# A change to a kernel

A Trainium2 kernel in Tile for eight cores. Each change is traced through the code before it is run; then its result is given, and at the end why.

## The inputs

From the reference program:

~~~python
D_MODEL = 1024
BATCH = 1
SEQ = 512
DEPTH = 2
N_EVEN = (DEPTH + 1) // 2
N_ODD = DEPTH // 2
EPS = 1e-6
GLA_HEADS = 4
GLA_DK = 64
GLA_DV = 128
GLA_RANK = 16
GLA_TAU = 16.0
GLA_CHUNK = 64
GLA_QK = GLA_HEADS * GLA_DK
GLA_V = GLA_HEADS * GLA_DV
SWA_HEADS = 8
SWA_KV_HEADS = 2
SWA_HEAD_DIM = 64
SWA_GROUP = SWA_HEADS // SWA_KV_HEADS
WINDOW = 128
SWA_BLOCK = 128
SWA_Q = SWA_HEADS * SWA_HEAD_DIM
SWA_KV = SWA_KV_HEADS * SWA_HEAD_DIM
N_BUCKETS = 32
MAX_DISTANCE = 128
IN_SPLITS = (GLA_QK, GLA_QK, GLA_V, GLA_V, GLA_RANK, SWA_Q, SWA_KV, SWA_KV)
IN_COLS = GLA_QK + GLA_QK + GLA_V + GLA_V + GLA_RANK + SWA_Q + SWA_KV + SWA_KV
MIX_OUT = GLA_V + SWA_Q
POOL_WINDOWS = (2, 4, 8, 16)
POOL_GROUP = D_MODEL // 4
D_FF = 4 * D_MODEL
kernel_name = "hybrid_gla_swa_pool_adaln"
_drawn_inputs = setup_float32
def setup_float32(seed: int = 0) -> dict:
    key = jax.random.key(0)
    ks = jax.random.split(key, 17)
    f32 = jnp.float32
    nrm = lambda k, s: jax.random.normal(k, s, f32)
    return {
        "x": nrm(ks[0], (BATCH, SEQ, D_MODEL)),
        "c": nrm(ks[1], (BATCH, D_MODEL)),
        "norm_w": 1.0 + 0.05 * nrm(ks[2], (DEPTH, 2, D_MODEL)),
        "ada_w": nrm(ks[3], (DEPTH, 2, D_MODEL, 3 * D_MODEL)) * (0.5 * D_MODEL ** -0.5),
        "ada_b": 0.01 * nrm(ks[4], (DEPTH, 2, 3 * D_MODEL)),
        "attn_w_in": nrm(ks[5], (N_EVEN, D_MODEL, IN_COLS)) * D_MODEL ** -0.5,
        "gla_w_gate": nrm(ks[6], (N_EVEN, GLA_RANK, GLA_QK)) * GLA_RANK ** -0.5,
        "gla_b_gate": 0.1 * nrm(ks[7], (N_EVEN, GLA_QK)),
        "gla_norm_w": 1.0 + 0.05 * nrm(ks[8], (N_EVEN, GLA_DV)),
        "attn_sinks": 0.5 * nrm(ks[9], (N_EVEN, SWA_HEADS)),
        "attn_w_out": nrm(ks[10], (N_EVEN, MIX_OUT, D_MODEL)) * MIX_OUT ** -0.5,
        "rel_bias": 0.5 * nrm(ks[11], (N_BUCKETS, SWA_HEADS)),
        "pool_w": nrm(ks[12], (N_ODD, 4, POOL_GROUP, POOL_GROUP)) * POOL_GROUP ** -0.5,
        "pool_scale": 1.0 + 0.1 * nrm(ks[13], (N_ODD, D_MODEL)),
        "mlp_w1": nrm(ks[14], (DEPTH, D_MODEL, D_FF)) * D_MODEL ** -0.5,
        "mlp_w2": nrm(ks[15], (DEPTH, D_FF, D_MODEL)) * D_FF ** -0.5,
        "final_norm_w": 1.0 + 0.05 * nrm(ks[16], (D_MODEL,)),
    }
def setup_float32(seed=0):
    import zlib
    import numpy as np
    out = dict(_drawn_inputs(seed))
    spreads = {}
    factors = {'gla_b_gate': 7.136,
     'gla_norm_w': 7.063,
     'attn_sinks': 8.0,
     'rel_bias': 2.931,
     'pool_scale': 3.237}
    for name, (base, spread) in spreads.items():
        noise = np.random.default_rng([zlib.crc32(name.encode()), seed]).standard_normal(out[name].shape)
        drawn = base * np.exp(spread * noise) if base else spread * noise
        out[name] = __import__('jax').numpy.asarray(drawn.astype(out[name].dtype))
    for name, factor in factors.items():
        out[name] = (out[name] * factor).astype(out[name].dtype)
    return out
def setup_inputs():
    return {k: jnp.asarray(v).astype(jnp.bfloat16) for k, v in setup_float32(0).items()}
~~~

## The kernel

This version passes the check below. Parts that the changes do not touch are left out, as marked.

~~~python
import numpy as np
import ml_dtypes
import concourse.bass as bass
from concourse import mybir
A = mybir.AluOpType
AF = mybir.ActivationFunctionType
AX = mybir.AxisListType
BF = mybir.dt.bfloat16
F32 = mybir.dt.float32
U16 = mybir.dt.uint16
ALL = [list(range(8))]
EIGHT = ("core_a", "core_b", "hbm")
NH = 2
T = 256
NB = 2
NCH = 4
TS = 32
HALO = 16
W = TS + HALO
EPS = 1e-6
NEG = -1e30
def input_shard_spec():
    return {
        "ada_w": (None, None, None, EIGHT),
        "ada_b": (None, None, EIGHT),
        "attn_sinks": (None, EIGHT),
        "rel_bias": (None, EIGHT),
        "attn_w_out": (None, None, EIGHT),
        "mlp_w1": (None, None, EIGHT),
        "mlp_w2": (None, EIGHT, None),
    }
def _t5_bucket(dist):
    d = np.maximum(dist, 1).astype(np.float64)
    large = 16 + (np.log(d / 16) / np.log(128 / 16) * 16).astype(np.int32)
    large = np.minimum(large, 31)
    return np.where(dist < 16, dist, large).astype(np.int32)
# ... lines 37 to 59 left out
def kernel(tc, ins, outs):
# ... lines 61 to 63 left out
    V, S, G, PE, SP = nc.vector, nc.scalar, nc.gpsimd, nc.tensor, nc.sync
# ... lines 65 to 67 left out
    ET = mybir.EngineType
    with tc.manual_schedule(engines={ET.PE, ET.Activation, ET.DVE}), \
            tc.sbuf_pool(name="sb", bufs=1) as sb, tc.sbuf_pool(name="wk", bufs=2) as wk, \
            tc.psum_pool(name="pa", bufs=2) as pa, tc.psum_pool(name="ps", bufs=6) as ps:
        def bank(shape, dt=F32, name="bank"):
            return ps.tile(shape, dt, name=name, tag="bank")
        def accb(shape, name):
            return pa.tile(shape, F32, name=name, tag="acc")
        def tl(shape, dt, name, tag=None):
            return sb.tile(shape, dt, name=name, tag=tag or name)
        share = {"L1": "lg", "rs1": "og", "x4": "pr", "fin": "osq", "xq4": "xq", "x3b": "U"}
        def wt(shape, dt, name):
            return wk.tile(shape, dt, name=name, tag=share.get(name, name))
        def after(inst, dep):
            if dep is not None:
                tc.add_manual_dep(inst.ins, dep.ins.name, mybir.DependencyInfo(mybir.DependencyClass.Sync, mybir.DependencyReason.DATA), reason="pace")
            return inst
        def ld(dst, src, dep=None, q=None):
            return after((q or SP).dma_start(out=dst, in_=src), dep)
        def col(ap):
            return ap.rearrange("(p o) -> p o", o=1)
# ... lines 89 to 91 left out
        ld(tab[:], tab_d[:, :], q=S)
        ident, oh, msk = tab[:, 0:128], tab[0:33, 128:512], tab[:, 512:712]
        vec = tl([44, 128], BF, "vec")
        ld(vec[32:44, :], ins["ada_b"].rearrange("l s (j p) -> (l s j) p", p=128), q=S)
        ld(vec[0:32, :], ins["norm_w"].rearrange("l s (k p) -> (l s k) p", p=128), q=S)
        xs = tl([128, 4, 1024], BF, "xs", "bigA")
        xv = ins["x"][0].rearrange("(n p) d -> p n d", p=128)
        ld(xs[:, 0:2], xv[:, 0:2])
# ... lines 100 to 134 left out
        V.memset(bandA[:, 0, 0:128], NEG)
        def warm(n):
            wb = bank([128, 512], name="warm")
            for _ in range(n):
                PE.matmul(wb[:], lhsT=ident, rhs=tab[:, 0:512], start=True, stop=True)
        def allgather(dst, src, pat, stream):
            with tc.collective(replica_groups=ALL, shared_outs=[dst], sems=1, stream=stream) as cc:
                n = cc.remote_dma_broadcast_einops(dst, src, remote_sem=cc.sems[0], repeat=pat)
                cc.wait_inc(cc.sems[0], n, acquire=[dst])
        ce = tl([128, 8], F32, "ce")
        S.activation(out=ce[:], in_=c_sb[:], func=AF.Exp, scale=-1.0)
# ... lines 146 to 151 left out
        def load_vecT():
            nonlocal vecT
            vecT_p = bank([128, 44], BF, "vecT_p")
            PE.transpose(vecT_p[:], vec[:], ident[0:44, 0:44])
            vecT = tl([128, 60], F32, "vecT")
            V.tensor_copy(vecT[:, 0:44], vecT_p[:])
# ... lines 158 to 161 left out
        def gemv(idx, name):
            n = len(idx)
            p = bank([128, 3 * n], F32, "gemv_p")
            for a, i in enumerate(idx):
                for j in range(3):
                    for k in range(8):
                        PE.matmul(p[:, 3 * a + j:3 * a + j + 1], lhsT=ada[i][:, k, j * 128:(j + 1) * 128],
                                  rhs=sc[:, k:k + 1], start=(k == 0), stop=(k == 7))
            snd = tl([128, 3 * n], F32, "snd" + name)
            dep = V.tensor_tensor(out=snd[:], in0=p[:], in1=vecT[:, 32 + 3 * idx[0]:32 + 3 * idx[0] + 3 * n], op=A.add)
            rcv = tl([128, 8, 3 * n], F32, "rcv" + name)
            allgather(rcv[:], snd[:], "R p f -> S p R f", "m")
            def finish():
                for a, i in enumerate(idx):
                    m = tl([128, 24], F32, f"mod{i}")
                    V.tensor_copy(m[:].rearrange("p (r j) -> p r j", j=3), rcv[:, :, 3 * a:3 * a + 3])
                    mods[i] = m
                    av = tl([128, 8], F32, f"A{i}")
                    V.scalar_tensor_tensor(out=av[:], in0=m[:, 8:16], scalar=1.0, in1=vecT[:, 8 * i:8 * i + 8], op0=A.add, op1=A.mult)
                    Avec[i] = av
            return dep, finish
        ssq = tl([128, 4], F32, "ssq")
        rst0 = tl([128, 4], F32, "rst0")
        bst = tl([128, 2, 2, 6], F32, "bst")
        lst0 = tl([128, 4], F32, "lst0")
        xn = tl([128, 4, 1024], BF, "xn", "bigB")
        xT = [bank([128, 2, 512], BF, "xT_p") for _ in range(4)]
        wl_p = bank([128, 128], BF, "wlrT_p")
        PE.transpose(wl_p[:], wlr[:].rearrange("p k r -> p (k r)"), ident)
        ext = tl([1, 384], BF, "ext")
        band_ld = lambda: ld(bandA[:, 1, :], bass.AP(ext.tensor, ext[:].offset, [list(ext[:].ap[0]), [1, 128], [1, 256]]), q=G)
        def stats(n2):
            a, b = (0, 1) if n2 == 0 else (3, 2)
            junk = tl([128, 1024], BF, "junk", "sg")
            S.activation(out=junk[:], in_=xs[:, a, :], func=AF.Square, scale=1.0 / 32, accum_out=ssq[:, a:a + 1])
            for q in range(2):
                V.bn_stats(out=bst[:, n2, q, :], in_=xs[:, b, q * 512:(q + 1) * 512])
            mv = tl([128, 2], F32, f"mv{n2}")
            V.bn_aggr(out=mv[:], in_=bst[:, n2])
            V.scalar_tensor_tensor(out=ssq[:, b:b + 1], in0=mv[:, 0:1], scalar=mv[:, 0:1], in1=mv[:, 1:2], op0=A.mult, op1=A.add)
        def rstd(n2):
            sl = slice(2 * n2, 2 * n2 + 2)
            S.activation(out=lst0[:, sl], in_=ssq[:, sl], func=AF.Ln, bias=epst[:, 0:1])
            S.activation(out=rst0[:, sl], in_=lst0[:, sl], func=AF.Exp, scale=-0.5)
        def norm0(n2):
            for n in (2 * n2, 2 * n2 + 1):
                V.tensor_scalar(out=xn[:, n, :], in0=xs[:, n, :], scalar1=rst0[:, n:n + 1], scalar2=None, op0=A.mult)
        def norm(n2):
            for n in (2 * n2, 2 * n2 + 1):
                for k in range(8):
                    PE.transpose(xT[k // 2][:, k % 2, n * 128:(n + 1) * 128], xn[:, n, k * 128:(k + 1) * 128], ident)
        load_vecT()
        ep = bank([1, 384], F32, "ext_p")
        PE.matmul(ep[:], lhsT=rel[:], rhs=oh, start=True, stop=True)
        warm(6)
        stats(0)
        wlrT = tl([128, 128], BF, "wlrT")
        S.copy(wlrT[:], wl_p[:])
        S.copy(ext[:], ep[:])
        band_ld()
        rstd(0)
# ... lines 223 to 227 left out
        norm0(1)
        warm(2)
        norm(1)
        Win = tl([128, 8, 9, 64], BF, "Win", "bigD")
        oth = pid + 1 - (pid % 2) * 2
        for blk, off in ((8, pid * 64 + 1024), (0, h64), (1, pid * 64 + 1552), (2, h64 + 256), (3, (pid // 4) * 64 + 2064),
                         (4, oth * 64 + 512), (5, pid * 64 + 512), (6, (pid // 4) * 64 + 2192)):
            ld(Win[:, :, blk, :], wv[:, :, bass.ds(off, 64)], None if blk == 8 else dep0)
        gnw = tl([128, 1], BF, "gnw")
        ld(gnw[64:128, :], col(ins["gla_norm_w"][0, bass.ds((pid % 2) * 64, 64)]), q=G)
# ... lines 238 to 244 left out
        def ld_ada(i, dep):
            ld(ada[i], ins["ada_w"][i // 2, i % 2].rearrange("(p k) n -> p k n", p=128), dep)
        w1 = [tl([128, 8, 512], BF, f"w1_{l}") for l in range(2)]
        w2 = [tl([128, 4, 1024], BF, f"w2_{l}") for l in range(2)]
        def ld_w1(l, dep):
            ld(w1[l][:], ins["mlp_w1"][l].rearrange("(k p) n -> p k n", p=128), dep)
        def ld_w2(l, dep):
            ld(w2[l][:], ins["mlp_w2"][l].rearrange("(m p) n -> p m n", p=128), dep)
# ... lines 253 to 258 left out
        pw = tl([128, 4, 2, 256], BF, "pw")
        ic = tl([128, NH, 8, TS], BF, "ic")
        ld(pw[:], ins["pool_w"][0].rearrange("g (k p) n -> p g k n", p=128), dep0)
        for hf in range(NH):
            ld(ic[:, hf].rearrange("p c t -> p (c t)"), cnt_d[bass.ds(pid + hf * 8, 1), :].to_broadcast([128, 8 * TS]), dep0)
        wp = bank([128, 8, 64], F32, "wp")
        PE.matmul(wp[:], lhsT=wlrT[:], rhs=bd[:], start=True, stop=True)
        S.copy(Win[:, :, 7, :], wp[:])
        xo = tl([128, 4, 128], BF, "xo")
        G.tensor_copy(xo[:], xs[:, :, bass.ds(pid * 128, 128)])
        warm(3)
        mod0_finish()
        hT = tl([128, 8, 512], BF, "hT", "bigC")
        for k in range(8):
            tp = xT[k // 2][:, k % 2, :]
            if k in (0, 2, 4, 6, 7):
                V.tensor_scalar(out=hT[:, k, :], in0=tp, scalar1=Avec[0][:, k:k + 1], scalar2=mods[0][:, k:k + 1], op0=A.mult, op1=A.add)
            else:
                S.activation(out=hT[:, k, :], in_=tp, func=AF.Identity, scale=Avec[0][:, k:k + 1], bias=mods[0][:, k:k + 1])
        vecT2_p = bank([128, 16], BF, "vecT2_p")
        PE.transpose(vecT2_p[:], vec2[:], ident[0:16, 0:16])
        V.tensor_copy(vecT[:, 44:60], vecT2_p[:])
        bgf = tl([128, 1], F32, "bgf")
# ... lines 282 to 285 left out
        Z = tl([64, 8, 128], F32, "Zst", "Z")
# ... lines 287 to 290 left out
        G.memset(XT1[:, :, 0:HALO], 0.0)
        Uall = tl([128, NH, 8, T], BF, "Uall", "bigE")
        xres = tl([128, 512], BF, "xres")
        tpo = bank([128, 512], BF, "xo_p")
        for n in range(4):
            PE.transpose(tpo[:, n * 128:(n + 1) * 128], xo[:, n, :], ident)
        S.copy(xres[:], tpo[:])
        sps = [accb([128, 2, 256], "s_p") for _ in range(2)]
        p3, p1, p2 = bank([128, 512], name="p3"), bank([128, 512], name="p1"), bank([128, 512], name="p2")
        def proj(p, i):
            for k in range(8):
                PE.matmul(p[:], lhsT=Win[:, k, i:i + 2, :], rhs=hT[:, k, :], start=(k == 0), stop=(k == 7))
        proj(p3, 7)
        ab = tl([128, 512], F32, "abt", "ab")
        S.activation(out=ab[:], in_=p3[:], func=AF.Abs, bias=bgf[:, 0:1])
        S.activation(out=ab[:], in_=ab[:], func=AF.Exp, scale=-1.0)
# ... lines 307 to 309 left out
        S.activation(out=ab[:], in_=ab[:], func=AF.Ln, bias=1.0)
        ls = tl([128, 512], F32, "ls")
        V.tensor_tensor(out=ls[:], in0=mn[:], in1=ab[:], op=A.subtract)
        proj(p1, 0)
        PE.matmul(sps[0][:], lhsT=flip, rhs=bandA[:], start=True, stop=False)
        PE.matmul(sps[1][:], lhsT=flip, rhs=bandA[:, 1:2, :].to_broadcast([128, 2, 256]), start=True, stop=False)
        sq = tl([128, 512], BF, "sq")
        bs, eb, enb = tl([64, 512], F32, "bs"), tl([64, 512], F32, "eb"), tl([64, 512], F32, "enb")
        qt, kt = tl([64, 512], BF, "qt"), tl([64, 512], BF, "kt")
# ... lines 319 to 321 left out
        def scan(h):
            t = slice(h * T, h * T + T)
            V.tensor_tensor_scan(out=bs[:, t], data0=reset[:, t], data1=ls[0:64, t], initial=0.0, op0=A.mult, op1=A.add)
        def exps(h):
            t = slice(h * T, h * T + T)
            S.activation(out=enb[:, t], in_=bs[:, t], func=AF.Exp, scale=-1.0 / 16)
            S.activation(out=eb[:, t], in_=bs[:, t], func=AF.Exp, scale=1.0 / 16)
        def mk_k(h):
            t = slice(h * T, h * T + T)
            V.tensor_tensor(out=kt[:, t], in0=p2[0:64, t], in1=enb[:, t], op=A.mult)
        def mk_q(h):
            t = slice(h * T, h * T + T)
            V.scalar_tensor_tensor(out=qt[:, t], in0=p1[0:64, t], scalar=0.125, in1=eb[:, t], op0=A.mult, op1=A.mult)
            decayed(h)
        def decayed(h):
            n0 = 4 * h + (h == 0)
            n = 4 * h + 4 - n0
            v = lambda t_, o: t_[:, (n0 + o) * 64:(n0 + o + n) * 64].rearrange("p (n c) -> p n c", c=64)
            G.tensor_tensor(out=v(qtd, 0), in0=v(qt, 0), in1=v(eb, -1)[:, :, 63:64].to_broadcast([64, n, 64]), op=A.mult)
        pvs = [None] * 2
        def values(b):
            h, j = b // 2, b % 2
            if j == 0:
                pvs[h] = bank([128, 2, 192], name="pv")
            for k in range(8):
                PE.matmul(pvs[h][:, j, :], lhsT=hT[:, k, b * 128:(b + 1) * 128], rhs=Win[:, k, 4:7, :], start=(k == 0), stop=(k == 7))
            if j == 1:
                S.copy(Vt[:, 2 * h:2 * h + 2, :], pvs[h][:])
        pr, pT, mx, nm, sm, se, den, U, dsb, apb, opb = ([None] * 2 for _ in range(11))
        def scores(h):
            sp_ = sps[h]
            for j in range(2):
                b = 2 * h + j
                lq = sq[64:128, b * 128:(b + 1) * 128]
                if b == 0:
                    PE.matmul(sp_[:, j, 128:256], lhsT=lq, rhs=skT[64:128, 128:256], start=False, stop=False)
                else:
                    PE.matmul(sp_[:, j, :], lhsT=lq, rhs=skT[64:128, b * 128:b * 128 + 256], start=False, stop=(j == 1))
        def smax(h):
            mx[h], nm[h], sm[h], se[h] = (wt([128, 2], F32, n) for n in ("mx", "nm", "sm", "se"))
            V.tensor_reduce(out=mx[h][:], in_=sps[h][:], axis=AX.X, op=A.max)
        def smax2(h):
            V.tensor_scalar(out=nm[h][:], in0=mx[h][:], scalar1=sinkf[:, 0:1], scalar2=-1.0, op0=A.max, op1=A.mult)
        def soft(h):
            pr[h] = wt([128, 2, 256], BF, "pr")
            for j in range(2):
                S.activation(out=pr[h][:, j, :], in_=sps[h][:, j, :], func=AF.Exp, bias=nm[h][:, j:j + 1], accum_out=sm[h][:, j:j + 1])
            S.activation(out=se[h][:], in_=nm[h][:], func=AF.Exp, bias=sinkf[:, 0:1])
        def soft2(h):
            den[h] = wt([128, 2], F32, "den")
            V.tensor_tensor(out=den[h][:], in0=sm[h][:], in1=se[h][:], op=A.add)
            V.reciprocal(out=den[h][:], in_=den[h][:])
            for j in range(2):
                V.tensor_scalar(out=pr[h][:, j, :], in0=pr[h][:, j, :], scalar1=den[h][:, j:j + 1], scalar2=None, op0=A.mult)
        def soft3(h):
            tp = bank([128, 4, 128], BF, "pT_p")
            for j in range(4):
                PE.transpose(tp[:, j, :], pr[h][:, j // 2, (j % 2) * 128:(j % 2) * 128 + 128], ident)
            pT[h] = wt([128, 4, 128], BF, "pT")
            S.copy(pT[h][:], tp[:])
        def swa_out(h):
            U[h] = wt([128, T], BF, "U")
            swo = bank([64, T], name="swo")
            for j in range(2):
                b = 2 * h + j
                o_ = swo[:, j * 128:(j + 1) * 128]
                if b > 0:
                    PE.matmul(o_, lhsT=Vt[:, b - 1, 128:192], rhs=pT[h][:, 2 * j, :], start=True, stop=False)
                PE.matmul(o_, lhsT=Vt[:, b, 128:192], rhs=pT[h][:, 2 * j + 1, :], start=(b == 0), stop=True)
            S.copy(U[h][0:64, :], swo[:])
        ken, abk, obs, ogs, lgs = ([None] * 2 for _ in range(5))
        def k_tr(h):
            kTp = bank([128, 2, 64], BF, "kTp")
            for j in range(2):
                b = 2 * h + j
                PE.transpose(kTp[:, j, :], kt[:, b * 128:(b + 1) * 128], ident[0:64, 0:64])
            ken[h] = wt([128, 2, 64], BF, "ken")
            V.tensor_copy(ken[h][:], kTp[:])
        def a_mm(h):
            abk[h] = bank([128, 6, 64], name="a_p")
            apb[h] = abk[h][:, 0:2, :]
            for n in range(4):
                pp = (n % 2) * 64
                cs = slice(h * T + n * 64, h * T + (n + 1) * 64)
                PE.matmul(apb[h][pp:pp + 64, n // 2, :], lhsT=kt[:, cs], rhs=qt[:, cs], start=True, stop=True)
        def ds_mm(h):
            dso = bank([64, 2, 128], name="ds_p")
            dsb[h] = (abk[h][0:64, 2:6, :].rearrange("p (a b) c -> p a (b c)", a=2), dso)
            for j in range(2):
                b = 2 * h + j
                for o in range(2):
                    PE.matmul(dsb[h][o][:, j, :], lhsT=ken[h][64 * o:64 * o + 64, j, :], rhs=Vt[64 * o:64 * o + 64, b, 0:128], start=True, stop=True)
        def state(g):
            if g == 7:
                return
            h, n = g // 4, g % 4
            d = dsb[h][n % 2][:, n // 2, :]
            if g == 0:
                V.tensor_copy(Z[:, 0, :], d)
            else:
                V.scalar_tensor_tensor(out=Z[:, g, :], in0=Z[:, g - 1, :], scalar=eb[:, g * 64 - 1:g * 64], in1=d, op0=A.mult, op1=A.add)
            G.tensor_copy(stb[:, g + 1, :], Z[:, g, :])
        def amask(h, i):
            pp = 64 * i
            V.copy_predicated(aT[pp:pp + 64, 2 * h:2 * h + 2, pp:pp + 64], mask[pp:pp + 64, :].unsqueeze(1).to_broadcast([64, 2, 64]), apb[h][pp:pp + 64])
        def o_mm(h):
            obs[h] = bank([128, T], name="o_p")
            op = obs[h][:]
            for j in range(2):
                b = 2 * h + j
                PE.matmul(op[:, j * 128:(j + 1) * 128], lhsT=Vt[:, b, 0:128], rhs=aT[:, b, :], start=True, stop=False)
                for i in range(2):
                    n = 2 * b + i
                    if n > 0:
                        PE.matmul(op[:, j * 128 + i * 64:j * 128 + (i + 1) * 64], lhsT=stb[:, n, :], rhs=qtd[:, n * 64:(n + 1) * 64], start=False, stop=(i == 1))
            osq = wt([128, T], BF, "osq")
            S.activation(out=osq[:], in_=op, func=AF.Square)
            return osq
        def o_gate(h):
            ogs[h] = wt([128, T], F32, "og")
            V.tensor_tensor(out=ogs[h][64:128, :], in0=obs[h][64:128, :], in1=gsl[64:128, h * T:h * T + T], op=A.mult)
        def o_rstd(h, osq):
            mb = bank([128, T], name="oms_p")
            PE.matmul(mb[:], lhsT=ones_dv[:], rhs=osq[:], start=True, stop=True)
            lg = lgs[h] = wt([128, T], F32, "lg")
            S.activation(out=lg[64:128, :], in_=mb[64:128, :], func=AF.Ln, bias=epst[64:128, 0:1])
            S.activation(out=lg[64:128, :], in_=lg[64:128, :], func=AF.Exp, scale=-0.5)
        def o_send(h):
            V.tensor_tensor(out=U[h][64:128, :], in0=ogs[h][64:128, :], in1=lgs[h][64:128, :], op=A.mult)
            allgather(Uall[:, h], U[h][:], "R p f -> S p R f", h)
# ... lines 452 to 455 left out
        scan(0)
        S.copy(skT[64:128, 128:640], p2[64:128, :])
        exps(0)
        scan(1)
        S.activation(out=sq[64:128, :], in_=p1[64:128, :], func=AF.Copy, scale=0.125)
        exps(1)
        mk_k(0)
# ... lines 463 to 486 left out
        S.activation(out=sg[64:128, :], in_=ls[64:128, :], func=AF.Exp)
        soft2(0)
        q0 = o_mm(0)
        soft3(0)
        V.scalar_tensor_tensor(out=gsl[64:128, :], in0=p3[64:128, :], scalar=gnf[64:128, 0:1], in1=sg[64:128, :], op0=A.mult, op1=A.mult)
        state(4)
# ... lines 493 to 498 left out
        swa_out(0)
        warm(6)
        o_send(0)
        state(6)
        soft(1)
        gown = tl([128, 1], F32, "gown")
        G.tensor_copy(gown[:], mods[0][:, bass.ds(pid + 16, 1)])
        def run(g):
            for _ in g:
                pass
        rall = tl([8, 512], BF, "rall")
        yo = [None] * 2
        def out_mm(h):
            y = yo[h] = bank([128, T], name="y_p")
            for r in range(8):
                PE.matmul(y[:], lhsT=wout[:, r, :], rhs=Uall[:, h, r, :], start=(r == 0), stop=(r == 7))
            return y
        def outproj(h):
            t0 = h * T
            y = yo[h] or out_mm(h)
            xb = wt([128, T], BF, "x1b")
            V.scalar_tensor_tensor(out=xb[:], in0=y[:], scalar=gown[:, 0:1], in1=xres[:, t0:t0 + T], op0=A.mult, op1=A.add)
            xq = wt([128, T], BF, "xq")
            pace = S.activation(out=xq[:], in_=xb[:], func=AF.Square)
            yield pace
            rp = bank([1, T], name="row_p")
            PE.matmul(rp[:], lhsT=ones_d[:, 0:1], rhs=xq[:], start=True, stop=True)
            rw = wt([1, T], BF, "rw")
            S.copy(rw[:], rp[:])
            xdst = XT1[:, :, HALO + t0:HALO + t0 + T]
            rdst = rall[:, t0:t0 + T]
            with tc.collective(replica_groups=ALL, shared_outs=[xdst, rdst], sems=2, stream=h) as cc:
                n0 = cc.remote_dma_broadcast_einops(xdst, xb[:], remote_sem=cc.sems[0], repeat="R p f -> S p R f")
                n1 = cc.remote_dma_broadcast_einops(rdst, rw[:], remote_sem=cc.sems[1], repeat="R p f -> S (R p) f")
                cc.wait_inc(cc.sems[0], n0, acquire=[xdst])
                cc.wait_inc(cc.sems[1], n1, acquire=[rdst])
        sw = [tl([1, 512], BF, f"sw{l}") for l in range(2)]
        def scale_w1(l, ks=range(8)):
            i = 2 * l + 1
            for k in ks:
                w = w1[l][:, k, :]
                if l == 1 and k >= 6:
                    S.activation(out=w, in_=w, func=AF.Copy, scale=Avec[i][:, k:k + 1])
                else:
                    V.tensor_scalar(out=w, in0=w, scalar1=Avec[i][:, k:k + 1], scalar2=None, op0=A.mult)
        def shift_col(l):
            sh = tl([128, 8], BF, f"shb{l}")
            V.tensor_copy(sh[:], mods[2 * l + 1][:, 0:8])
            return sh
        def shift_row(l, sh):
            if l == 0:
                sp_ = bank([1, 512], name="sw_p")
                for k in range(8):
                    PE.matmul(sp_[:], lhsT=sh[:, k:k + 1], rhs=w1[l][:, k, :], start=(k == 0), stop=(k == 7))
                return sp_
            cp = bank([128, 4], name="swc_p")
            for m in range(4):
# ... lines 556 to 558 left out
            V.tensor_copy(cb[:], cp[:])
            return cb
        def shift_row2(cb):
            sp_ = bank([1, 512], name="sw_p")
            for m in range(4):
                PE.matmul(sp_[:, m * 128:(m + 1) * 128], lhsT=cb[:, m:m + 1], rhs=ident, start=True, stop=True)
            return sp_
        pwp = tl([128, 4, 2, 256], BF, "pwp", "Z")
        def prep_pool0():
            pgate = tl([128, 8], BF, "pgate")
            V.tensor_tensor(out=pgate[:], in0=mods[2][:, 16:24], in1=vecT[:, 52:60], op=A.mult)
            tp_ = bank([8, 128], BF, "pgT_p")
            PE.transpose(tp_[:], pgate[:], ident)
            pgT = tl([8, 128], BF, "pgT")
            S.copy(pgT[:], tp_[:])
            return pgT
        pgb = [None] * 2
        def pool_gate(g2):
            pgb[g2] = bank([128, 2, 256], name="pg_p")
            for c in range(4):
                i = 4 * g2 + c
                PE.matmul(pgb[g2][:, c // 2, (c % 2) * 128:(c % 2) * 128 + 128], lhsT=ident[0:8, i:i + 1].to_broadcast([8, 128]), rhs=dg[:], start=True, stop=True)
        def pool_w(g):
            for k in range(2):
                V.scalar_tensor_tensor(out=pwp[:, g, k, :], in0=pw[:, g, k, :], scalar=Avec[2][:, 2 * g + k:2 * g + k + 1], in1=pgb[g // 2][:, g % 2, :], op0=A.mult, op1=A.mult)
        H = tl([128, NH, 4, T], BF, "H", "ada0")
        P0 = tl([128, NH, 2, 8, 4, W], BF, "P0", "bigD")
        S0 = tl([128, NH, 2, 8, 4, W], BF, "S0", "bigE")
        XT3 = tl([128, NH, 2, 8, 4, TS], BF, "XT3", "bigC")
        RSB = tl([128, NH, 8, 3 * TS], BF, "RSB")
        P1 = tl([128, NH, 2, 8, 4, TS], BF, "P1", "bigA")
        S1 = tl([128, NH, 2, 8, 4, TS], BF, "S1", "bigB")
        OG = tl([128, NH, 8, 256], BF, "OG", "ada123")
        X = [None] * 2
        first_mm = [None, None]
        class Mlp:
            def __init__(self, l, h):
                self.l, self.h, self.z_, self.pre, self.ys = l, h, [None] * 4, [False] * 4, [None] * 8
                t0 = h * T
                if l == 0:
                    self.xr = lambda k: XT1[:, k, HALO + t0:HALO + t0 + T]
                else:
                    self.xr = lambda k: XT3[:, h, k // 4, :, k % 4, :]
                    self.rs = RSB[:, h, :, 0:2 * TS].bitcast(F32)
                    self.std = RSB[0:1, h, :, 2 * TS:3 * TS]
                self.P = (P0 if l == 0 else P1)[:, h]
                self.D = (S0 if l == 0 else S1)[:, h]
            def rank1(self, m, first):
                PE.matmul(self.z_[m][:], lhsT=sw[self.l][:, m * 128:(m + 1) * 128], rhs=self.std, start=first, stop=not first)
            def z(self, *ms, ks=range(8), pre=False):
                l, h = self.l, self.h
                for m in ms:
                    if ks[0] == 0:
                        self.z_[m] = bank([128, T], name="z_p")
                        self.pre[m] = pre
                        if pre:
                            self.rank1(m, True)
                    for k in ks:
                        first_mm[l] = PE.matmul(self.z_[m][:], lhsT=w1[l][:, k, m * 128:(m + 1) * 128], rhs=self.xr(k),
                                                start=(k == 0 and not pre), stop=(k == 7 and pre))
            def stat(self):
                h = self.h
                msp = bank([128, T], name="ms1_p")
                L = wt([128, T], F32, "L1")
                std = wt([1, T], BF, "std1")
                rs = wt([128, T], F32, "rs1")
                PE.matmul(msp[:], lhsT=ones1[0:8, :], rhs=rall[:, h * T:h * T + T], start=True, stop=True)
                S.activation(out=L[:], in_=msp[:], func=AF.Ln, bias=epst[:, 0:1])
                S.activation(out=std[:], in_=L[0:1, :], func=AF.Exp, scale=0.5)
                S.activation(out=rs[:], in_=L[:], func=AF.Exp, scale=-0.5)
                self.rs = rs[:].rearrange("p (s t) -> p s t", t=TS)
                self.std = std[:].rearrange("p (s t) -> p s t", t=TS)
            def ev(self, *ms):
                for m in ms:
                    z = self.z_[m]
                    if not self.pre[m]:
                        self.rank1(m, False)
                    rl = wt([128, T], BF, "rl")
                    V.scalar_tensor_tensor(out=rl[:].rearrange("p (s t) -> p s t", t=TS), in0=z[:].rearrange("p (s t) -> p s t", t=TS),
                                           scalar=0.0, in1=self.rs, op0=A.max, op1=A.mult)
                    S.activation(out=H[:, self.h, m, :], in_=rl[:], func=AF.Square)
            def ymm(self, cs, ms):
                for c in cs:
                    if self.ys[c] is None:
                        self.ys[c] = bank([128, T], name="y_p")
                    for m in ms:
                        PE.matmul(self.ys[c][:], lhsT=w2[self.l][:, m, c * 128:(c + 1) * 128], rhs=H[:, self.h, m, :], start=(m == 0), stop=(m == 3))
            def y(self, *c2s):
                l, h, P = self.l, self.h, self.P
                o = HALO if l == 0 else 0
                gate = mods[2 * l + 1]
                for c2 in c2s:
                    if l == 0 and c2 == 0:
                        if h == 0:
                            G.memset(P[:, :, 0, :, 0:HALO], 0.0)
                        else:
                            G.tensor_copy(P[:, :, 0, :, 0:HALO], P0[:, 0, :, 7, :, TS:W])
                    if c2 == 0:
                        self.ymm(range(2), range(3))
                        self.ymm(range(2), (3,))
                    else:
                        self.ymm((2 * c2, 2 * c2 + 1), range(4))
                    for j in range(2):
                        c = 2 * c2 + j
                        yv = self.ys[c][:].rearrange("p (s t) -> p s t", t=TS)
                        Pc = P[:, c // 4, :, c % 4, o:o + TS]
                        if j == 0:
                            V.tensor_scalar(out=Pc, in0=yv, scalar1=gate[:, 16 + c:17 + c], scalar2=None, op0=A.mult)
                        else:
                            S.activation(out=Pc, in_=yv, func=AF.Copy, scale=gate[:, 16 + c:17 + c])
                    if l == 0 and c2 % 2 == 1:
                        g = c2 // 2
                        (G if g == 0 else V).tensor_copy(P[:, g, 1:8, :, 0:HALO], P[:, g, 0:7, :, TS:W])
            def send(self):
                P, D, h = self.P, self.D, self.h
                dst = [D[:, g] for g in range(2)]
                with tc.collective(replica_groups=ALL, shared_outs=dst, sems=2, stream=h) as cc:
                    ns = [cc.remote_dma_broadcast_einops(dst[g], P[:, g], remote_sem=cc.sems[g], rearrange="R p S c t -> S p R c t") for g in range(2)]
                    for g in range(2):
                        cc.wait_inc(cc.sems[g], ns[g], acquire=[dst[g]])
        def mixer(h):
            t0 = h * T
            xw = wt([128, 8, W], BF, "xw")
            G.tensor_copy(xw[:], XT1[:, :, bass.ds(pid * TS + t0, W)])
            xq = wt([128, 8, W], BF, "xq2")
            x2 = tl([128, 8, TS], F32, f"x2_{h}")
            gs = [slice(4 * g, 4 * g + 4) for g in range(2)]
            xp = [accb([128, 4, W], "X") for _ in range(2)]
            for g in range(2):
                PE.matmul(xp[g][:], lhsT=ident, rhs=xw[:, gs[g]], start=True, stop=False)
                for r in range(8):
                    PE.matmul(xp[g][:], lhsT=ident, rhs=S0[:, h, g, r], start=False, stop=(r == 7))
                S.activation(out=xq[:, gs[g]], in_=xp[g][:], func=AF.Square)
                yield
            msp = bank([128, W], name="ms2_p")
            for c in range(8):
                PE.matmul(msp[:], lhsT=ones_d[:], rhs=xq[:, c, :], start=(c == 0), stop=(c == 7))
            L = wt([128, W], F32, "L2")
# ... lines 697 to 702 left out
            for g in (1, 0):
                S.copy(x2[:, gs[g]], xp[g][:, :, HALO:W])
            yield
            yp = [bank([128, 4, TS], name="yp") for _ in range(2)]
            def pool_mm(g, src, last):
                for c in range(4 * g, 4 * g + 4):
                    for k in range(2):
                        PE.matmul(yp[g][:, c % 4, :], lhsT=pwp[:, c // 2, k, (c % 2) * 128:(c % 2) * 128 + 128], rhs=src(2 * (c // 2) + k),
                                  start=False, stop=(last and k == 1 and c % 4 == 3))
            for g in range(2):
                PE.matmul(yp[g][:], lhsT=zero[:], rhs=ident, start=True, stop=False)
                pool_mm(g, lambda k: xh[:, k, HALO:W], False)
            fin = wt([128, 8, TS], BF, "fin")
            t2, t4, t8 = wt([128, 6, W], BF, "t2"), wt([128, 4, W], BF, "t4"), wt([128, 2, W], BF, "t8")
# ... lines 717 to 732 left out
            for g in range(2):
                pool_mm(g, lambda k: plb[:, k, :], True)
            for g in range(2):
                V.tensor_tensor(out=x3b[:, gs[g]], in0=x2[:, gs[g]], in1=yp[g][:], op=A.subtract)
                S.activation(out=xq3[:, gs[g]], in_=x3b[:, gs[g]], func=AF.Square)
            for g in range(2):
                V.tensor_tensor(out=x3[:, gs[g]], in0=x2[:, gs[g]], in1=yp[g][:], op=A.subtract)
# ... lines 740 to 747 left out
            S.activation(out=r3[:, 2 * TS:3 * TS], in_=L3[:], func=AF.Exp, scale=0.5)
            dst = [XT3[:, h, 0], XT3[:, h, 1], RSB[:, h]]
            src = [x3b[:, gs[0]], x3b[:, gs[1]], r3[:]]
            pat = ["R p c t -> S p R c t"] * 2 + ["R p f -> S p R f"]
            with tc.collective(replica_groups=ALL, shared_outs=dst, sems=3, stream=h) as cc:
                ns = [cc.remote_dma_broadcast_einops(dst[i], src[i], remote_sem=cc.sems[i], repeat=pat[i]) for i in range(3)]
                for i in range(3):
                    cc.wait_inc(cc.sems[i], ns[i], acquire=[dst[i]])
            yield
        def final(h):
            fs = [accb([128, 4, TS], "F") for _ in range(2)]
            x4 = wt([128, 8, TS], F32, "x4")
            xq = wt([128, 8, TS], BF, "xq4")
            xf = wt([128, 8, TS], BF, "xf4")
            for g in range(2):
                gg = slice(4 * g, 4 * g + 4)
                for r in range(8):
                    PE.matmul(fs[g][:], lhsT=ident, rhs=S1[:, h, g, r], start=(r == 0), stop=(r == 7))
                V.tensor_tensor(out=x4[:, gg], in0=fs[g][:], in1=X[h][:, gg], op=A.add)
                S.activation(out=xq[:, gg], in_=x4[:, gg], func=AF.Square)
                V.tensor_tensor(out=xf[:, gg], in0=x4[:, gg], in1=vecT[:, 44 + 4 * g:48 + 4 * g].unsqueeze(2).to_broadcast([128, 4, TS]), op=A.mult)
                yield
            tp = bank([128, 2, 128], BF, "ot_p")
            for j in range(4):
                for i in range(2):
                    PE.transpose(tp[32 * j:32 * j + 32, i, :], xf[:, 2 * j + i, :], ident)
            m4 = bank([128, 1], name="ms4_p")
            for j in range(4):
                for c in range(8):
                    PE.matmul(m4[32 * j:32 * j + 32, :], lhsT=xq[:, c, :], rhs=ones_d[:, 0:1], start=(c == 0), stop=(c == 7))
# ... lines 778 to 780 left out
            ot = wt([128, 256], BF, "ot")
            V.tensor_scalar(out=ot[:], in0=tp[:].rearrange("p a b -> p (a b)"), scalar1=L4[:, 0:1], scalar2=None, op0=A.mult)
            allgather(OG[:, h], ot[:], "R p f -> S p R f", h)
            yield
            for j in range(4):
                (SP if j % 2 == 0 or h == 0 else S).dma_start(
                    out=out[0, h * T:(h + 1) * T, j * 256:(j + 1) * 256].rearrange("(r p) d -> p r d", p=TS), in_=OG[32 * j:32 * j + 32, h])
            yield
        m0A, m0B, m1A, m1B = Mlp(0, 0), Mlp(0, 1), Mlp(1, 0), Mlp(1, 1)
        xA, xB, fA, fB = mixer(0), mixer(1), final(0), final(1)
        mod1_finish()
        sw0_p = shift_row(0, shift_col(0))
        amask(1, 0)
        amask(1, 1)
        soft2(1)
        scale_w1(0, (0, 1, 2, 3))
        o0, o1 = outproj(0), outproj(1)
        out_mm(0)
        q1 = o_mm(1)
        S.copy(sw[0][:], sw0_p[:])
        scale_w1(0, (4, 5))
        o_gate(1)
        next(o0)
        soft3(1)
        run(o0)
        scale_w1(0, (6, 7))
        o_rstd(1, q1)
        swa_out(1)
        o_send(1)
        _, mod2_finish = gemv([2], "c")
        warm(3)
        m0A.z(0, 1)
        m0A.stat()
        pace = next(o1)
        ld_ada(3, pace)
        ld_w1(1, pace)
        m0A.ev(0, 1)
        m0A.z(2, pre=True)
        run(o1)
        mod2_finish()
        m0A.ev(2)
        m0A.z(3, pre=True)
        m0A.ev(3)
        dg = prep_pool0()
        m0A.y(0)
        pool_gate(0)
        pool_w(0)
        m0A.y(1)
        pool_w(1)
        pool_gate(1)
        _, mod3_finish = gemv([3], "d")
        m0A.y(2)
        pool_w(2)
        m0A.y(3)
        m0A.send()
        m0B.stat()
        m0B.z(0)
        ld_w2(1, first_mm[0])
        m0B.z(1)
        m0B.ev(0, 1)
        pool_w(3)
        m0B.z(2, pre=True)
        m0B.ev(2)
        mod3_finish()
        sh1 = shift_col(1)
        m0B.z(3, pre=True)
        m0B.ev(3)
        next(xA)
        next(xA)
        m0B.y(0)
        next(xA)
        m0B.y(1)
        next(xA)
        m0B.y(2)
        next(xA)
        m0B.y(3)
        m0B.send()
        next(xA)
        swc = shift_row(1, sh1)
        scale_w1(1, range(5))
        next(xB)
        sw1_p = shift_row2(swc)
        S.copy(sw[1][:], sw1_p[:])
        next(xB)
        scale_w1(1, range(5, 8))
        m1A.z(0, ks=range(4))
        next(xB)
        m1A.z(0, ks=range(4, 8))
        m1A.z(1)
        next(xB)
        m1A.z(2)
        next(xB)
        m1A.ev(0, 1, 2)
        m1A.z(3, pre=True)
        next(xB)
        m1A.ev(3)
        m1A.y(0, 1, 2, 3)
        m1A.send()
        m1B.z(0)
        m1B.z(1)
        m1B.ev(0, 1)
        m1B.z(2, pre=True)
        m1B.ev(2)
        next(fA)
        next(fA)
        m1B.z(3, pre=True)
        m1B.ev(3)
        m1B.y(0)
        next(fA)
        m1B.y(1)
        run(fA)
        m1B.y(2, 3)
        m1B.send()
        next(fB)
        warm(4)
        run(fB)
~~~

## The check

Each version is built for the chip and then run in the instruction-level simulator with its race detector on. The run must end, and the outputs must be finite and agree with the reference within bounds. A version can fail by a data race, a semaphore race, a deadlock, NaN or inf, wrong values, a read of memory that it has not written, or a refusal by the build. The simulator fills memory that was never written with NaN and refuses most reads of bytes that still belong to an earlier tile. Tile gives a tile its slot at its first write; tiles of one tag take their slots in the order in which the code first writes them, while other ready work may be reordered; a deadlock over slots is found when the kernel is built.

## Change 1, to the kernel above

~~~diff
--- before.py
+++ after.py
@@ -373,12 +373,16 @@
             V.reciprocal(out=den[h][:], in_=den[h][:])
             for j in range(2):
                 V.tensor_scalar(out=pr[h][:, j, :], in0=pr[h][:, j, :], scalar1=den[h][:, j:j + 1], scalar2=None, op0=A.mult)
-        def soft3(h):
-            tp = bank([128, 4, 128], BF, "pT_p")
+        tps = [None] * 2
+        def soft3(h, now=True):
+            tp = tps[h] = bank([128, 4, 128], BF, "pT_p")
             for j in range(4):
                 PE.transpose(tp[:, j, :], pr[h][:, j // 2, (j % 2) * 128:(j % 2) * 128 + 128], ident)
+            if now:
+                soft3b(h)
+        def soft3b(h):
             pT[h] = wt([128, 4, 128], BF, "pT")
-            S.copy(pT[h][:], tp[:])
+            S.copy(pT[h][:], tps[h][:])
         def swa_out(h):
             U[h] = wt([128, T], BF, "U")
             swo = bank([64, T], name="swo")
@@ -424,7 +428,7 @@
         def amask(h, i):
             pp = 64 * i
             V.copy_predicated(aT[pp:pp + 64, 2 * h:2 * h + 2, pp:pp + 64], mask[pp:pp + 64, :].unsqueeze(1).to_broadcast([64, 2, 64]), apb[h][pp:pp + 64])
-        def o_mm(h):
+        def o_mm(h, now=True):
             obs[h] = bank([128, T], name="o_p")
             op = obs[h][:]
             for j in range(2):
@@ -434,9 +438,11 @@
                     n = 2 * b + i
                     if n > 0:
                         PE.matmul(op[:, j * 128 + i * 64:j * 128 + (i + 1) * 64], lhsT=stb[:, n, :], rhs=qtd[:, n * 64:(n + 1) * 64], start=False, stop=(i == 1))
-            osq = wt([128, T], BF, "osq")
-            S.activation(out=osq[:], in_=op, func=AF.Square)
-            return osq
+            def square():
+                osq = wt([128, T], BF, "osq")
+                S.activation(out=osq[:], in_=op, func=AF.Square)
+                return osq
+            return square() if now else square
         def o_gate(h):
             ogs[h] = wt([128, T], F32, "og")
             V.tensor_tensor(out=ogs[h][64:128, :], in0=obs[h][64:128, :], in1=gsl[64:128, h * T:h * T + T], op=A.mult)
@@ -537,7 +543,7 @@
             i = 2 * l + 1
             for k in ks:
                 w = w1[l][:, k, :]
-                if l == 1 and k >= 6:
+                if False:
                     S.activation(out=w, in_=w, func=AF.Copy, scale=Avec[i][:, k:k + 1])
                 else:
                     V.tensor_scalar(out=w, in0=w, scalar1=Avec[i][:, k:k + 1], scalar2=None, op0=A.mult)
@@ -586,14 +592,15 @@
         S0 = tl([128, NH, 2, 8, 4, W], BF, "S0", "bigE")
         XT3 = tl([128, NH, 2, 8, 4, TS], BF, "XT3", "bigC")
         RSB = tl([128, NH, 8, 3 * TS], BF, "RSB")
-        P1 = tl([128, NH, 2, 8, 4, TS], BF, "P1", "bigA")
-        S1 = tl([128, NH, 2, 8, 4, TS], BF, "S1", "bigB")
+        P1 = tl([128, NH, 4, 8, 2, TS], BF, "P1", "bigA")
+        S1 = tl([128, NH, 4, 8, 2, TS], BF, "S1", "bigB")
         OG = tl([128, NH, 8, 256], BF, "OG", "ada123")
         X = [None] * 2
         first_mm = [None, None]
         class Mlp:
             def __init__(self, l, h):
                 self.l, self.h, self.z_, self.pre, self.ys = l, h, [None] * 4, [False] * 4, [None] * 8
+                self.rl = [None] * 4
                 t0 = h * T
                 if l == 0:
                     self.xr = lambda k: XT1[:, k, HALO + t0:HALO + t0 + T]
@@ -628,15 +635,19 @@
                 S.activation(out=rs[:], in_=L[:], func=AF.Exp, scale=-0.5)
                 self.rs = rs[:].rearrange("p (s t) -> p s t", t=TS)
                 self.std = std[:].rearrange("p (s t) -> p s t", t=TS)
-            def ev(self, *ms):
+            def sq(self, *ms):
+                for m in ms:
+                    S.activation(out=H[:, self.h, m, :], in_=self.rl[m][:], func=AF.Square)
+            def ev(self, *ms, act=True):
                 for m in ms:
                     z = self.z_[m]
                     if not self.pre[m]:
                         self.rank1(m, False)
-                    rl = wt([128, T], BF, "rl")
+                    rl = self.rl[m] = wt([128, T], BF, "rl")
                     V.scalar_tensor_tensor(out=rl[:].rearrange("p (s t) -> p s t", t=TS), in0=z[:].rearrange("p (s t) -> p s t", t=TS),
                                            scalar=0.0, in1=self.rs, op0=A.max, op1=A.mult)
-                    S.activation(out=H[:, self.h, m, :], in_=rl[:], func=AF.Square)
+                    if act:
+                        self.sq(m)
             def ymm(self, cs, ms):
                 for c in cs:
                     if self.ys[c] is None:
@@ -661,7 +672,7 @@
                     for j in range(2):
                         c = 2 * c2 + j
                         yv = self.ys[c][:].rearrange("p (s t) -> p s t", t=TS)
-                        Pc = P[:, c // 4, :, c % 4, o:o + TS]
+                        Pc = P[:, c // 4, :, c % 4, o:o + TS] if l == 0 else P[:, c // 2, :, c % 2, :]
                         if j == 0:
                             V.tensor_scalar(out=Pc, in0=yv, scalar1=gate[:, 16 + c:17 + c], scalar2=None, op0=A.mult)
                         else:
@@ -671,10 +682,11 @@
                         (G if g == 0 else V).tensor_copy(P[:, g, 1:8, :, 0:HALO], P[:, g, 0:7, :, TS:W])
             def send(self):
                 P, D, h = self.P, self.D, self.h
-                dst = [D[:, g] for g in range(2)]
-                with tc.collective(replica_groups=ALL, shared_outs=dst, sems=2, stream=h) as cc:
-                    ns = [cc.remote_dma_broadcast_einops(dst[g], P[:, g], remote_sem=cc.sems[g], rearrange="R p S c t -> S p R c t") for g in range(2)]
-                    for g in range(2):
+                n = 2 if self.l == 0 else 4
+                dst = [D[:, g] for g in range(n)]
+                with tc.collective(replica_groups=ALL, shared_outs=dst, sems=n, stream=h) as cc:
+                    ns = [cc.remote_dma_broadcast_einops(dst[g], P[:, g], remote_sem=cc.sems[g], rearrange="R p S c t -> S p R c t") for g in range(n)]
+                    for g in range(n):
                         cc.wait_inc(cc.sems[g], ns[g], acquire=[dst[g]])
         def mixer(h):
             t0 = h * T
@@ -761,8 +773,9 @@
             xf = wt([128, 8, TS], BF, "xf4")
             for g in range(2):
                 gg = slice(4 * g, 4 * g + 4)
-                for r in range(8):
-                    PE.matmul(fs[g][:], lhsT=ident, rhs=S1[:, h, g, r], start=(r == 0), stop=(r == 7))
+                for q in range(2):
+                    for r in range(8):
+                        PE.matmul(fs[g][:, 2 * q:2 * q + 2], lhsT=ident, rhs=S1[:, h, 2 * g + q, r], start=(r == 0), stop=(r == 7))
                 V.tensor_tensor(out=x4[:, gg], in0=fs[g][:], in1=X[h][:, gg], op=A.add)
                 S.activation(out=xq[:, gg], in_=x4[:, gg], func=AF.Square)
                 V.tensor_tensor(out=xf[:, gg], in0=x4[:, gg], in1=vecT[:, 44 + 4 * g:48 + 4 * g].unsqueeze(2).to_broadcast([128, 4, TS]), op=A.mult)
@@ -793,35 +806,36 @@
         amask(1, 0)
         amask(1, 1)
         soft2(1)
-        scale_w1(0, (0, 1, 2, 3))
+        scale_w1(0)
         o0, o1 = outproj(0), outproj(1)
         out_mm(0)
-        q1 = o_mm(1)
+        q1 = o_mm(1, False)
         S.copy(sw[0][:], sw0_p[:])
-        scale_w1(0, (4, 5))
+        next(o0)
+        soft3(1, False)
+        run(o0)
+        q1 = q1()
+        soft3b(1)
         o_gate(1)
-        next(o0)
-        soft3(1)
-        run(o0)
-        scale_w1(0, (6, 7))
         o_rstd(1, q1)
         swa_out(1)
         o_send(1)
         _, mod2_finish = gemv([2], "c")
-        warm(3)
+        warm(1)
         m0A.z(0, 1)
         m0A.stat()
-        pace = next(o1)
+        m0A.ev(0, 1)
+        m0A.z(2, pre=True)
+        next(o1)
+        m0A.ev(2)
+        run(o1)
+        mod2_finish()
+        m0A.z(3, pre=True)
+        pace = first_mm[0]
         ld_ada(3, pace)
         ld_w1(1, pace)
-        m0A.ev(0, 1)
-        m0A.z(2, pre=True)
-        run(o1)
-        mod2_finish()
-        m0A.ev(2)
-        m0A.z(3, pre=True)
+        dg = prep_pool0()
         m0A.ev(3)
-        dg = prep_pool0()
         m0A.y(0)
         pool_gate(0)
         pool_w(0)
@@ -848,7 +862,6 @@
         next(xA)
         next(xA)
         m0B.y(0)
-        next(xA)
         m0B.y(1)
         next(xA)
         m0B.y(2)
@@ -870,21 +883,18 @@
         next(xB)
         m1A.z(2)
         next(xB)
-        m1A.ev(0, 1, 2)
-        m1A.z(3, pre=True)
+        m1A.ev(0, 1, act=False)
+        m1A.z(3, ks=range(4), pre=True)
         next(xB)
-        m1A.ev(3)
+        m1A.z(3, ks=range(4, 8), pre=True)
+        m1A.sq(0, 1)
+        m1A.ev(2, 3)
         m1A.y(0, 1, 2, 3)
         m1A.send()
-        m1B.z(0)
-        m1B.z(1)
-        m1B.ev(0, 1)
-        m1B.z(2, pre=True)
-        m1B.ev(2)
+        for m in range(4):
+            m1B.z(m, pre=True)
+            m1B.ev(m)
         next(fA)
-        next(fA)
-        m1B.z(3, pre=True)
-        m1B.ev(3)
         m1B.y(0)
         next(fA)
         m1B.y(1)
~~~

### Trace

1. The hunks in the diff's order.
   - `soft3` is split into the transposes (`pT_p`, tag "bank") and `soft3b` (`pT`, a copy on the Activation engine).
   - `o_mm` may return `square` as a closure (`osq`, bank `o_p`).
   - `scale_w1` puts all eight slices on the Vector engine.
   - `P1`, `S1` go from `[128, NH, 2, 8, 4, TS]` to `[128, NH, 4, 8, 2, TS]` (tags bigA, bigB).
   - `Mlp` gains `self.rl`, `sq` and `ev(act=)`.
   - `y` has a new `Pc` index for layer 1.
   - `send` uses 2 or 4 groups and semaphores.
   - `final` accumulates `fs[g]` in two halves.
   - The driver reorders `scale_w1(0)`, `soft3(1)`, `q1`, `o0`, `o1`, `ev`, `ld_ada(3)`, `ld_w1(1)`.
   - One `next(xA)` between `m0B.y(0)` and `m0B.y(1)` goes.
   - The m1A and m1B tails are reordered, and one `next(fA)` goes.

2. `soft3` and `soft3b`. For h=0 the call `soft3(0)` still copies at once. For h=1 the order is `soft3(1, False)`, `run(o0)`, `q1()`, `soft3b(1)`. `tps[1]` is set by `tp = tps[h] = bank(...)` before `S.copy(pT[h][:], tps[h][:])`. `pr[1]` is finished by `soft2(1)` earlier. Closed by `soft3b(1)` standing before `swa_out(1)`, the reader of `pT[1]`.

3. `square`. Does `op` survive until the call? It views `obs[1]`, which `o_gate(1)` reads after `q1 = q1()`. Banks in first-write order around it: `sw_p`, `y_p`, `o_p`, `pT_p`, `row_p`, `oms_p`. That is six, and `sw_p` is copied out by `S.copy(sw[0][:], sw0_p[:])` before the later ones are needed. The next, `swo`, reuses the oldest of the six. None waits on a later one. Closed.

4. Layout of `P1`, `S1`. Per partition and half, 2·8·4·32 = 2048 elements before and 4·8·2·32 = 2048 after, so the slot size is unchanged. `P[:, c // 2, :, c % 2, :]` gives `[128, 8, 32]`, matching `yv`: c=0 goes to (0,0), c=3 to (1,1), c=7 to (3,1). `send` in layer 1 sends `P[:, g]` = `[128, 8, 2, 32]` under `"R p S c t -> S p R c t"` for g 0..3, with four semaphores, and one `wait_inc` each. Layer 0 keeps n=2. Closed.

5. `final`. `fs[g][:, 2*q:2*q+2]` is `[128, 2, 32]` and `S1[:, h, 2*g+q, r]` is `[128, 2, 32]`. For g=1, q=1 the index is 3, holding chunks 6 and 7, and `fs[1][:, 2:4]` is chunks 6 and 7. Does the second `start=True`, in the same bank, hurt the first half? The Trainium skill's page "PSUM — Partial Sum Buffer" says that this flag clears bits over the bank but not data. The q=0 group has already reached r=7, so its sums stay and nothing is added to them again. Closed.

6. `ev(act=False)`. Tag "rl" has two buffers in `wk`. `m1A.ev(0, 1, act=False)` fills both. `m1A.sq(0, 1)` reads both before `ev(2, 3)` writes new ones. m=2 was accumulated by `m1A.z(2)`; m=3 by `z(3, ks=range(4), pre=True)` and then `range(4, 8)`, and `pre[3]` stays true, since `ks[0] == 0` holds only in the first call. k=7 carries the stop. Closed.

7. Layer 0 reorder. `m0A.ev(0, 1)` needs `self.rs` and `self.std` from `m0A.stat()`, which precedes it, and `sw[0]`, copied earlier. `pace = first_mm[0]` is set by `m0A.z(3, pre=True)`, just before. `next(o1)` and `run(o1)` still exhaust `outproj(1)`, which has one yield. `prep_pool0()` comes after `mod2_finish()`. Closed.

8. `final` generators. There are four yields: two in the loop, one after the allgather, one at the end. fA now gets `next`, `next`, then `run(fA)`, which exhausts it. Closed.

9. The removed `next(xA)`. Was it a spare step? Count in the old driver for xA: two after `m0B.ev(3)`, one after each of `y(0)`, `y(1)`, `y(2)`, one after `m0B.send()`: 6. For xB: after `scale_w1(1, range(5))`, after the `sw[1]` copy, after `z(0, ks=range(4))`, after `z(1)`, after `z(2)`, after `z(3, pre=True)`: 6. No `run(xA)` or `run(xB)` exists.

10. How many yields has `mixer`? Four are printed: two in the `for g` loop, one after the `x2` copies, one at the very end. Lines 697–702, 717–732 and 740–747 are left out, but the count follows without them. A `next` on an exhausted generator raises StopIteration, so six successful calls need at least six yields. The collective that fills `XT3` and `RSB` stands after line 747, with only the last `yield` behind it. The old version must have run it, so the sixth call reached that last yield. The count is exactly six, and the collective lies in the sixth segment. The diff does not touch `mixer`'s body.

11. The new count for xA: two, then one after `y(1)`, one after `y(2)`, one after `send()`: 5. xA stops at the fifth yield. `with tc.collective(replica_groups=ALL, shared_outs=dst, sems=3, stream=h)` is never traced for h=0. All cores run the same program, so no peer sends these bytes either.

12. Is there another writer of `XT3[:, 0]` or `RSB[:, 0]`? Their declarations and that collective's `dst` are the only printed producers. Readers: `m1A.z(0, ks=range(4))` takes `self.xr = XT3[:, h, k // 4, :, k % 4, :]` with h=0, and `rank1` and `ev` take `RSB[:, 0]`. At `m1A.z(0, ...)` xB has done only two calls, so not even the h=1 half has been written. `XT3` shares tag "bigC" with `hT` and gets its slot at its first write, yet the first access traced is a read. Those bytes are unwritten, or still `hT`'s.

13. Could a different fault come earlier? `X[h]` is read by `final(0)`; its assignment is in left-out lines, so whether it lies in the sixth segment cannot be seen, but `final` is traced after `m1A.z`. A wait that never ends does not follow: the skipped collective takes its waits with it along with its sends. The layer 0 traffic of `m0B.send()` is unaffected.

14. Weighing. Hunks 2–8 hold on the printed lines. The generator count is certain on every schedule: six segments, five calls, and the dropped segment is the send of the first half's residual and statistics. The first consequence is the layer 1 matmul reading `XT3[:, 0]`, never written. A refusal at build because the tile has no slot, or NaN from the fill, are lesser alternatives. The forecast is a read of unwritten memory.

Verdict before the run: it reads memory that it has not written, or goes out of bounds (chance of passing: 3 in 100).

### Result

The version read memory that it had not written, or went out of bounds.

~~~text
concourse.bass_interp.WorkerFailure: Worker process crashed during simulation: 2 (exit code 1), 3 (exit code 1), 4 (exit code 1), 5 (exit code 1), 6 (exit code 1), 7 (exit code 1)
Worker 2 raised RuntimeError: Attempt to read data for sbuf tensor XT3_620 (id: 107) accessed memory that's potentially conflicting with
- hT_328 (line 77, id: 55)
(The other workers' errors are in this exception's `raised`, and on stderr.)
~~~

## Trying a fix

Steps 9 to 12 already found this fault. `XT3_620` shares tag "bigC" with `hT_328`; five `next(xA)` calls leave untraced the sixth segment, whose collective fills `XT3[:, 0]`, so `m1A.z(0, ks=range(4))` meets `hT`'s bytes. The deleted call between `m0B.y(0)` and `m0B.y(1)` must return.

~~~diff
--- before.py
+++ after.py
@@ -863,4 +863,5 @@
         next(xA)
         m0B.y(0)
+        next(xA)
         m0B.y(1)
         next(xA)
~~~

With two, one, one, one and one calls, `xA` reaches six, so the sends of `XT3[:, 0]` and `RSB[:, 0]` are traced before `m1A.z(0, ks=range(4))`. The six segments stand again where the passing version had them, so the bank order there is a known one. The risk is a fault in the reordered `m1A` and `m1B` tails or the four-group `send` that the stopped run never reached; steps 4 to 8 found none, so a pass is likely. Chance of passing: 89 in 100.

The patched version passed the check.

The run confirms that the sixth `next(xA)` was the only thing missing on the simulator; the patched version was not run on a chip. The patch cures the fault, since the half's writes are issued again. It gives up one part of the change, `m0B.y(0)` directly followed by `m0B.y(1)`. The try says that the call between these two must return, but the count asks only for a sixth call before `m1A.z(0, ks=range(4))`; no other place for it was tried. The new layouts, the four-group `send` and the reordered tails passed only together, so no run proves any of them alone.

## Why change 1 failed

The rule is Python's, and the message shows its effect: a generator runs only as far as it is advanced, and work behind the last yield reached is never issued. Before the change six calls per instance met six segments. On the chip the result would be wrong too: no printed line that is reached writes `XT3[:, 0]`, so layer 1 would multiply old bytes (not run).

The trace in hindsight. Steps 9 to 12 decided it, and they hold on a recount: xA 2+1+1+1+1 = 6 before and 2+1+1+1 = 5 after, xB 6.

Step 10 inferred the yield count past left-out lines, soundly, from the passing calls. Step 13 left open where `X[h]` is set. Since the build got through `final(0)` and the simulation ran, `X[0]` was likely set within the first five segments. Step 14 kept a build refusal and NaN as alternatives; the message settles that doubt. The pass of the patched version agrees with steps 2 to 8, which found no other fault.

To carry over. When a change adds or removes a `next()` on a generator that emits kernel code, count the calls against the yields for each instance, and see which sends and writes lie behind the last yield that is reached.
